# A change to a kernel

A Trainium2 kernel in raw Bass. Each change is traced through the code before it is run; then its result is given, and at the end why.

## The inputs

From the reference program:

~~~python
D_MODEL = 1024
BATCH = 1
SEQ = 256
DEPTH = 2
MIX_WIDTH = D_MODEL
SSD_HEADS = 8
SSD_HEAD_DIM = 64
SSD_INNER = SSD_HEADS * SSD_HEAD_DIM
SSD_GROUPS = 2
SSD_STATE = 128
SSD_CONV = 4
SSD_CHUNK = 256
SSD_XBC = SSD_INNER + 2 * SSD_GROUPS * SSD_STATE
SC_HEADS = 4
SC_HEAD_DIM = 64
SC_WIDTH = SC_HEADS * SC_HEAD_DIM
SC_CONV = 3
NSA_HEADS = 4
NSA_HEAD_DIM = 64
NSA_WIDTH = NSA_HEADS * NSA_HEAD_DIM
NSA_KV = NSA_HEAD_DIM
CMP_BLOCK = 32
CMP_STRIDE = 16
CMP_HIDDEN = 128
SEL_BLOCK = 64
SEL_TOPK = 16
SEL_LOCAL = 2
WINDOW = 512
Q_BLOCK = 128
ROPE_THETA = 10000.0
D_FF = 2752
FFN_CONV = 3
EPS = 1e-6
NEG = -1e30
FORCE = 1e9
IN_SIZES = (SSD_INNER, SSD_XBC, SSD_HEADS, SC_WIDTH, SC_WIDTH, SC_WIDTH, NSA_WIDTH,
            NSA_KV, NSA_KV, NSA_KV, NSA_KV, NSA_KV, NSA_KV, 3 * NSA_HEADS)
N_IN = sum(IN_SIZES)
GRID_W = 64
CTX_LEN = 256
N_MIXERS = 4
N_MOD = 9
D_FF_2 = 2816
ROPE_BASE = 10000.0
ROPE_DIM = 64
NEG_INF = -1e30
MLA_HEADS = 8
MLA_Q_RANK = 512
MLA_NOPE = 128
def setup_inputs(seed=0):
    out = dict(first_inputs(seed))
    for name, value in second_inputs(seed + 1).items():
        if name != "x":
            out[name + "_2"] = value
    return out
def setup_inputs(seed=0):
    import zlib
    import numpy as np
    out = dict(_drawn_inputs(seed))
    spreads = {}
    factors = {'ssd_d': 5.875,
     'ssd_norm_w': 3.509,
     'cmp_k_pos': 8.0,
     'cmp_v_pos': 8.0,
     'ffn_norm_w': 3.17,
     'ffn_conv_b': 3.16,
     'final_norm_w': 2.776,
     'mod_b_2': 2.872,
     'norm_g_2': 8.0,
     'final_norm_g_2': 2.802,
     'mla_q_norm_2': 8.0,
     'mla_kv_norm_2': 8.0,
     'swa_sink_2': 8.0}
    for name, (base, spread) in spreads.items():
        noise = np.random.default_rng([zlib.crc32(name.encode()), seed]).standard_normal(out[name].shape)
        drawn = base * np.exp(spread * noise) if base else spread * noise
        out[name] = jnp.asarray(drawn.astype(out[name].dtype))
    for name, factor in factors.items():
        out[name] = (out[name] * factor).astype(out[name].dtype)
    return out
~~~

## The kernel

This version passes the check below. Parts that the changes do not touch are left out, as marked.

~~~python
from contextlib import ExitStack
import concourse.bass as bass
import numpy as np
from concourse import mybir
F32 = mybir.dt.float32
F32R = mybir.dt.float32r
ALU = mybir.AluOpType
ACT = mybir.ActivationFunctionType
AXX = mybir.AxisListType.X
P = 128
DM = 1024
KD = DM // P
T = 256
EPS = 1e-6
NEG = -1e30
LAYERS = 2
# ... lines 17 to 21 left out
FF1_UP = [f"l{_l}_up" for _l in range(LAYERS)]
CMP_BLOCK, CMP_STRIDE, N_CMP = 32, 16, 15
TM = HEADS + 64 + 64 + 12
U_KCVC, U_VCKC, U_KS, U_KW, U_Q, U_SCB, U_SCC, U_SCH, U_XBC, U_Z, U_TILES = 0, 1, 2, 3, 4, 6, 8, 10, 12, 20, 24
PAD = 3
UW = PAD + T
# ... lines 28 to 37 left out
MOD_PANELS = LAYERS * N_MOD * DM // MODW
MOD_FIRST, MOD_COUNT = {"mod": 0}, {"mod": MOD_PANELS}
CHUNKS = LAYERS * N_MOD * KD
STAGES = []
for _l in range(LAYERS):
# ... lines 43 to 59 left out
THIN_DOWN = [f"l{_l}_down" for _l in range(LAYERS)]
# ... lines 61 to 90 left out
for _l in range(LAYERS):
    WHOLE_AFTER[f"l{_l}_in", IN_ORDER[6]] = [(f"l{_l}_cmp", n) for n in range(2)]
STREAM = ([(name, count, width, True) for name, count, width in STAGES] + [("mod", MOD_PANELS, KD * MODW, False)]
          + [(f"l{l}_cmp", 2, PANEL, False) for l in range(LAYERS)] + [(f"mla_pair{p}", 2, PAIR_W, False) for p in range(4)])
# ... lines 95 to 107 left out
for _k, (_name, _n, _) in enumerate(ORDER):
# ... lines 109 to 112 left out
NORMS = (([whole_norm(KD), whole_norm(4), whole_norm(KD)] * LAYERS)[1:] + [whole_norm(KD, T, 2 * T), whole_norm(KD, 0, 2 * T)]
         + [BY_STREAM, whole_norm(2, 0, 2 * T), whole_norm(4, 0, 2 * T)] + [BY_STREAM] * 3 + [whole_norm(KD)] * 2)
def table(widths):
    out, at = {}, 0
# ... lines 117 to 120 left out
PARAMS, PARAM_W = table(
    [(f"{n}{l}", w) for l in range(LAYERS) for n, w in (
# ... lines 123 to 125 left out
    + [("final1", KD), ("cond", KD * 2), ("mod_norm", LAYERS * 3 * KD), ("mod_b", LAYERS * N_MOD * KD),
       ("final2", KD), ("q_norm", 4), ("kv_norm", 2), ("sink", SWA_HEADS)])
CONSTS, CONST_W = table([("ident", P), ("tri", 2 * T), ("rot", P), ("cos1", T), ("sin1", T), ("cos2", T), ("sin2", T),
# ... lines 129 to 132 left out
        self.at = {}
    def take(self, name, n):
        base = self.at.get(name, 0)
        self.at[name] = base + n
        return base
class Chain:
    def __init__(self, eng, sem):
        self.eng, self.sem, self.n = eng, sem, 0
    def __call__(self, ins):
        self.n += 1
        ins.then_inc(self.sem, 1)
        self.eng.wait_ge(self.sem, self.n)
# ... lines 145 to 160 left out
    at = KD * P if (name, n) == raws_of(name, 1)[-1] and name.endswith("_in") else 0
# ... lines 162 to 166 left out
ENTERED = {at: i + 1 for i, at in enumerate(ENTERED)}
# ... lines 168 to 173 left out
def two_blocks(nc, xT, ctxT, params_d, consts_d, weights, out_d):
    ctx = ExitStack()
    with ctx:
# ... lines 177 to 185 left out
        def S(name):
            if name not in sems:
                sems[name] = ctx.enter_context(nc.semaphore(name))
            return sems[name]
# ... lines 190 to 195 left out
        h_wide = [sb(f"h_{n}", [P, KD, 2 * T], F32R, at=H + 16384 * i) for i, n in enumerate(("hi", "lo"))]
        h_thin = [sb(f"hx_{n}", [P, KD, T], F32R, at=H + 8192 * i) for i, n in enumerate(("hi", "lo"))]
        raw_in = [sb(f"raw_{n}", [P, KD - 1, RAW_W], F32R, at=H + 16384 + 7232 * i) for i, n in enumerate(("hi", "lo"))]
# ... lines 199 to 215 left out
        modT = sb("modT", [P, LAYERS * N_MOD * KD, 2])
# ... lines 217 to 234 left out
        decays = [sb(f"decays{i}", [P, 2, 384], at=H + at) for i, at in enumerate((16384, 29696))]
# ... lines 236 to 243 left out
        raw_end = [sb(f"raw_end_{n}", [P, RAW_W], F32R, at=A + 6144 + 2048 * i) for i, n in enumerate(("hi", "lo"))]
        cond_diag = sb("cond_diag", [P, 2, 512], at=A + 4096)
        cva = sb("cva", [P, 2, 2, T], at=H)
        raw_last = [sb(f"raw_last_{n}", [P, T], F32R, at=H + 4096 + 1024 * i) for i, n in enumerate(("hi", "lo"))]
# ... lines 248 to 260 left out
        bank = [ctx.enter_context(nc.psum_tensor(f"bank{b}", [P, 512], F32)) for b in range(8)]
# ... lines 262 to 264 left out
        def con(name, a=0, b=None):
            at, w = CONSTS[name]
            return consts[:, at + a:at + (w if b is None else b)]
# ... lines 268 to 271 left out
        ident = con("ident")
        U, at = region(0, U_TILES, UW)
        xc, at = region(at, 8, T)
        xdt, at = region(at, 2, INNER)
        yss = U[:, 0:4, PAD:UW]
        nsa_y = U[:, 4:6, PAD:UW]
        krq, at = region(at, 4, T)
        tm, at = region(at, 2, TM)
        acsT, at = region(at, T)
        nPCT, at = region(at, 2, P)
        lat_hi = sb("lat_hi", [P, 6, 512], F32R, at=M)
        lat_lo = [sb(f"lat_lo{i}", [P, 3, 512], F32R, at=H + 16384 * i + 10240) for i in range(2)]
        key_rope, at = region(6 * 512, 512)
# ... lines 285 to 295 left out
        sq_q, at = region(KD * 2 * T, 8, T)
        sq_qrot, at = region(at, 8, T)
        sq_k, at = region(at, SWA_KV, 512)
        sq_v, at = region(at, 4, T)
# ... lines 300 to 305 left out
        def lat_unit(u):
            p, b = u // 4, u % 4
            return p, b, slice(b * P, (b + 1) * P), 512 if b < 2 else T
        def h_of(N):
            return h_wide if N > T else h_thin
        def raw_of(k, shifted=False):
            if k == KD - 1:
                return raw_end if shifted else raw_last
            return [x[:, k, :] for x in raw_in]
        def hidden(half, N):
            return half[:, :].rearrange("p (n t) -> p n t", t=N)
        def mod(l, c, k, s):
            q = (l * N_MOD + c) * KD + k
            return modT[:, q, s:s + 1]
        def ctx_scaled(k):
            return sil[:, k % 2, k // 2 % 2 * T:k // 2 % 2 * T + T]
        def part_bank(m, s):
            return bank[6] if (m, s) == (KD - 2, 1) else bank[4] if s else bank[4 + m % 2]
        mla_out_bank = bank[2][:, :]
        swa_out_bank = bank[0][:, 0:T]
        def out_bank(m):
            return bank[(0, 2, 3, 4, 5, 6, 0, 2)[m]]
        def token_sum(b):
            return bank[7][:, 4 * b:4 * b + 4]
        rstd_spread = bank[7][:, T:2 * T]
        def head_sum(b):
            return bank[1][:, 4 * b:4 * b + 4]
        head_rstd = bank[1][:, T:2 * T]
        def in_bank(j):
            return bank[(j + 1) % 2 if j < 9 else 0]
        halves = (slice(0, 64), slice(64, P))
        def compressed(u):
            return bank[1][:, 0:2 * N_CMP] if u else bank[2][:, T:T + 2 * N_CMP]
        def nsa_unit(u):
            i, b = u // 2, u % 2
# ... lines 341 to 346 stand in the diff
        @block.sync
        def _(sp):
            for q in (0, 2, 3):
                sp.dma_start(res[:, 2 * q:2 * q + 2, 0:T], xT[:, 2 * q:2 * q + 2, :]).then_inc(S(f"x_in{q}"), 16)
            sp.sem_inc(S("raw_free"), RAW)
            for k, (name, n, width) in enumerate(ORDER):
                if (name, n) == ("l0_in", IN_ORDER[3]):
                    sp.dma_start(params[:, KD:PARAM_W], params_d[:, KD:PARAM_W]).then_inc(S("params_in"), 16)
                if (name, n) == ("l0_in", IN_ORDER[4]):
                    sp.dma_start(consts[:, P:CONST_W], consts_d[:, P:CONST_W]).then_inc(S("consts_in"), 16)
                if (name, n) == ("l0_out", 0):
                    sp.dma_start(res[:, :, T:2 * T], ctxT).then_inc(S("ctx_in"), 16)
                sp.wait_ge(S("raw_free"), k + 1)
                slot = raw_slot(name, n)
                src = weights[name][n]
                if name == "mod":
                    src = weights[name][n * P:(n + 1) * P].rearrange("q p k -> q (p k)")
                begin = FRONT_HALVES[0][1] if k == 0 else 0
                if begin:
                    sp.dma_start(raw[slot][:, 0:begin], src[:, 0:begin]).then_inc(S("front_landed"), 16)
                sp.dma_start(raw[slot][:, begin:width], src[:, begin:width]).then_inc(S(f"landed{slot}"), 16)
            for i in range(KD // 2):
                sp.wait_ge(S("final_out"), 2 * i + 2)
                sp.dma_start(out_d[:, 2 * i:2 * i + 2, :], normed_f[:, 2 * i:2 * i + 2, 0:T]).then_inc(S("stored"), 16)
            sp.wait_ge(S("stored"), 16 * (KD // 2))
        @block.gpsimd
        def _(pool):
            for n in inv:
                nc.gpsimd.memset(inv[n][:, :], 1.0 / n).then_inc(S("fills"), 1)
            nc.gpsimd.memset(eps[:, :], EPS).then_inc(S("fills"), 1)
            nc.gpsimd.memset(eps_squared[:, :], EPS * EPS).then_inc(S("fills"), 1)
            def short_products(l):
                pool.wait_ge(S("in_scaled"), 8 * l + 7)
                pool.wait_ge(S("in_evac"), 10 * l + 10)
                for t in range(2):
                    cc = U[:, U_SCC + t, PAD:UW]
                    nc.gpsimd.tensor_tensor(cc, cc, U[:, U_SCH + t, PAD:UW], ALU.mult).then_inc(S("short_prod"), 1)
# ... lines 384 to 389 left out
            for i, (squares, adds, a, b) in enumerate(NORMS):
# ... lines 391 to 398 left out
                if i % 3 == 0 and i // 3 < LAYERS:
# ... lines 400 to 402 left out
        def _(pe):
            tally = Tally()
            take = tally.take
            def mm(out, lhsT, rhs, start, stop):
                return nc.tensor.matmul(out, lhsT, rhs, start=start, stop=stop, skip_group_check=True)
# ... lines 408 to 435 left out
            def cols(w, a, n=P):
                return both(w, slice(None), slice(a, a + n))
# ... lines 438 to 488 left out
            def norm_by_stream():
# ... lines 490 to 492 left out
                def one(s):
                    at = slice(s * T, (s + 1) * T)
# ... lines 495 to 523 left out
            def first_panels(name, order, ready, sums, sums_at=4):
                ws = {}
                for s in order:
                    at = slice(s * T, (s + 1) * T)
                    for n in range(2):
                        for k in range(KD):
# ... lines 530 to 533 left out
                            for half in range(2):
                                last = mm3(bank[2 * n + half][:, at], cols(ws[n], (half * KD + k) * P),
                                           both(h_wide, slice(None), k, at), k == 0, k == KD - 1)
# ... lines 537 to 540 left out
            def project_by_stream(name, ready):
# ... lines 542 to 544 left out
                for n in range(KD // 2):
                    w = panel(name, n)
                    for s, at in ((0, slice(0, T)), (1, slice(T, 2 * T))) if n == KD // 2 - 1 else ((0, slice(0, 2 * T)),):
                        for t in range(2):
# ... lines 549 to 554 left out
                            for k in range(0 if m else MLA_OUT_BEGUN, KD):
                                if m == 0:
                                    ready(k)
                                last = mm3(o[:, at], cols(w, (t * KD + k) * P), both(h, slice(None), k, at),
# ... lines 559 to 566 left out
            def down_by_stream(name, mid_base):
# ... lines 568 to 570 left out
                def tile(m, w, k, at, s=0):
                    return mm3(part_bank(m, s)[:, at], cols(w, k * P), both(f, slice(None), k, at), k == 0, k == HALF_FF - 1)
                ws = []
                for m in range(KD):
# ... lines 575 to 577 left out
                    for k in range(HALF_FF):
                        if m == 0 and k in (0, HALF_FF - 1):
                            pe.wait_ge(S("ff_mid"), mid_base + HALF_FF - (0 if k else 1))
                        last = tile(m, ws[m], k, slice(0, 2 * T if m < KD - 2 else T))
                    last.then_inc(S("panels_used" if m < KD - 2 else "part_done"), 1)
                for m in (KD - 2, KD - 1):
                    if m == KD - 1:
                        pe.wait_ge(S("res_done"), b + KD - 1)
                    for k in range(HALF_FF):
                        last = tile(m, ws[m], k, slice(T, 2 * T), 1)
# ... lines 588 to 591 left out
            def project(name, N, ready):
                b = take("res_done", KD)
                h = h_of(N)
                for n in range(KD // 2):
                    w = panel(name, n)
                    for t in range(2):
# ... lines 598 to 600 left out
                        for k in range(0 if m else SWA_OUT_BEGUN, KD):
                            if m == 0:
                                ready(k)
                            last = mm3(bank[4 + t][:, 0:N] if m else swa_out_bank, cols(w, (t * KD + k) * P),
                                       both(h, slice(None), k), k == 0, k == KD - 1)
                        last.then_inc(S("panels_used" if t else "half_panel"), 1)
            def down(name, N, mid_base):
# ... lines 608 to 611 left out
                for n in [panel_at(name, step) for step in range(KD * per)]:
# ... lines 613 to 616 left out
                    for k in range(HALF_FF):
# ... lines 618 to 622 left out
                        else:
                            last = mm3(bank[4 + m % 2][:, 0:N], cols(w, k * P), both(f, slice(None), at), *edges)
                    last.then_inc(S("panels_used"), 1)
            def up(name, count, N, sem, ready=None, first=0):
                b = take(sem, count)
                h = h_of(N)
                for n in range(first, count):
                    w = panel(name, n)
                    if n >= 2:
                        pe.wait_ge(S(sem), b + n - 1)
                    for half in range(2):
                        o = bank[2 * (n % 2) + half][:, 0:N]
                        for k in range(KD):
                            if ready and n == half == 0:
                                ready(k)
                            last = mm3(o, cols(w, (half * KD + k) * P), both(h, slice(None), k), k == 0, k == KD - 1)
# ... lines 639 to 694 left out
            def mixers(l):
# ... lines 696 to 698 left out
                e = take("in_evac", 10)
# ... lines 700 to 703 left out
                for k in range(KD):
# ... lines 705 to 709 left out
                    for tb in range(2):
                        o, x = bank[2 + tb][:, 0:T], both(h, slice(None), k, slice(tb * P, (tb + 1) * P))
# ... lines 712 to 741 left out
                    if l == 0:
                        pe.wait_ge(S("cond_diag"), 4 * i + 4)
                        if i == 0:
                            pe.wait_ge(S("rstd_kept"), 1)
                        else:
                            pe.wait_ge(S("cond_act"), i)
                        mm(bank[7][:, :], inv[1024][:, :], cond_diag[:, i % 2, :], True, True).then_inc(S("cond_spread"), 1)
                held = {}
                def taken(i):
                    if 3 <= i < 10 or i == 11:
                        pe.wait_ge(S("in_scaled"), q + (i - 2 if i < 10 else 8))
                    else:
                        pe.wait_ge(S("in_evac"), e + min(i, 9) + 1)
                def in_steps(a, b):
                    for i in range(a, b):
                        j, t, k = i // 16, i // 8 % 2, i % 8
                        if t == k == 0:
                            held[0] = panel(L + "_in", IN_ORDER[j])
                            if j >= 3:
                                taken(j - 1 if j > 9 else j - 2)
                        last = mm3(in_bank(j)[:, t * T:(t + 1) * T], cols(held[0], (t * KD + k) * P),
                                   both(h, slice(None), k), k == 0, k == KD - 1)
                        if t and k == KD - 1:
                            last.then_inc(S("panels_used"), 1)
                in_steps(32, 34)
                if l == 0:
                    pe.wait_ge(S("ident_in"), 16)
                spread_rstd(l)
                in_steps(34, 42)
                spread_condition(0)
                in_steps(42, 50)
# ... lines 773 to 782 stand in the diff
                a = dtw[:, 7, :].rearrange("p (b h) -> p b h", b=2)
                d = take("dt_ready", 1)
                pe.wait_ge(S("dt_ready"), d + 1)
                tri = con("tri").rearrange("p (b t) -> p b t", b=2)
                mm(bank[5][:, 0:HEADS], tri[:, 0, 0:P], a[:, 0, :], True, True)
                mm(bank[5][:, 8:16], tri[:, 0, P:T], a[:, 0, :], True, False)
                mm(bank[5][:, 8:16], tri[:, 1, P:T], a[:, 1, :], False, True)
                for at in (0, 32):
                    mm(bank[5][at:at + HEADS, T:2 * T], a[:, 0, :], tri[:, 0, :], True, False)
                for at in (0, 32):
                    last = mm(bank[5][at:at + HEADS, T:2 * T], a[:, 1, :], tri[:, 1, :], False, True)
                last.then_inc(S("cumulated"), 1)
                in_steps(72, 80)
                spread_condition(3)
                in_steps(80, 96)
                tk = take("tpos_ready", 1)
                pe.wait_ge(S("tpos_ready"), tk + 1)
                pe.wait_ge(S("raw_free"), RAW_AT[L + "_cmp", 0] + RAW)
                ws = [whole(L + "_cmp", c) for c in range(2)]
                for i in range(CMP_BLOCK // 2):
                    for c in range(2):
                        rows, at = 64 * c + 32 * (i % 2), (16 * c + i) * N_CMP
                        last = mm(bank[6][rows:rows + 32, 0:P], tpos[:, at:at + 32], ws[c][:, i * P:(i + 1) * P], i < 2, i >= 14)
                        if i == 15:
                            last.then_inc(S("raw_free"), 1)
                x, d, n0 = 8 * l, 4 * l, 4 * l
                def scores(u):
                    i, _, qs, W = nsa_unit(u)
                    if u == 0:
                        pe.wait_ge(S("kv_ready"), l + 1)
                    else:
# ... lines 814 to 816 left out
                    for r in range(2):
                        for h2, rows in enumerate(halves):
                            mm(bank[2 + h2][:, r * W:(r + 1) * W], krq[rows, 2 + i, qs], krq[rows, r ^ h2, 0:W], True, True)
                    mm(compressed(u), krq[:, 2 + i, qs], kc[:, :, :].rearrange("p h n -> p (h n)"), True,
# ... lines 821 to 845 left out
                def spread(t):
# ... lines 847 to 852 left out
                    for h2, at in enumerate((0, 32)):
# ... lines 854 to 856 left out
                def head_pair(t):
# ... lines 858 to 861 left out
                    for kb, to, at in ((0, slice(0, T), slice(0, T)), (1, slice(P, T), slice(T, 384))):
                        for h2, rows in enumerate(halves):
                            hh = 2 * t + h2
                            last = mm(o[rows, to], xdt[:, kb, hh * 64:(hh + 1) * 64], p[:, h2, at], kb == 0, kb == 1)
# ... lines 866 to 883 left out
                def product(u):
# ... lines 885 to 887 left out
                    for h2, rows in enumerate(halves):
                        mm(o[rows, 0:P], vc[:, :], nPCT[0:N_CMP, h2, :], True, False)
                    for c in range(2 * b + 2):
                        branch, kb = divmod(c, b + 1)
                        for h2, rows in enumerate(halves):
                            last = mm(o[rows, 0:P], tm[:, kb, 8 + 64 * branch:72 + 64 * branch],
# ... lines 894 to 898 left out
                def out_part(n, ks):
                    for t in range(2):
                        for k in ks:
# ... lines 902 to 906 left out
                            last = mm3(out_bank(2 * n + t)[:, 0:T], cols(ws[n], (t * KD + k) * P), both(h, slice(None), k),
# ... lines 908 to 968 left out
            for l in range(LAYERS):
                mixers(l)
                ffn1_raw(l)
                if l == LAYERS - 1:
# ... lines 973 to 978 left out
            for i, n in ((2, 1), (3, 3)):
                w = panel("mla_down", n)
                pe.wait_ge(S("lat_evac"), i - 1)
                for t in range(2 if n < 3 else 1):
                    for k in range(KD):
                        last = mm3(bank[2 * (i % 2) + t][:, :], cols(w, (t * KD + k) * P), both(h, slice(None), k),
# ... lines 985 to 990 left out
            for b4 in range(4):
                blk = slice(b4 * P, (b4 + 1) * P)
# ... lines 993 to 996 left out
            mm(bank[4][:, 0:T], con("rot"), key_rope[:, 0:T], True, True).then_inc(S("rotated"), 1)
# ... lines 998 to 1014 left out
            def pair_keys(p):
# ... lines 1016 to 1022 left out
                for t in range(2, 4):
                    tile_free(p, t)
                    for tb in range(2):
                        b4 = 2 * (t - 2) + tb
                        o, blk = pair_bank(p, t)[:, tb * T:(tb + 1) * T], slice(b4 * P, (b4 + 1) * P)
# ... lines 1028 to 1041 left out
            def pair_rot(p):
                _, qr, _, _, _ = pairs[p % 2]
                pe.wait_ge(S("pair_evac"), 7 * p + 7)
                mm(rot_bank(p)[:, 0:T], con("rot"), qr[:, 0:T], True, True).then_inc(S("pair_rot"), 1)
            def lat_scores(u):
# ... lines 1047 to 1054 left out
                if b < 2:
                    for h2, rows in enumerate(halves):
                        mm(bank[h2][:, 0:T], qrot[rows, q], key_rope[rows, 0:T], False, False)
                for h2, rows in enumerate(halves):
                    last = mm(bank[h2][:, W - T:W], qr[rows, q], key_rope[rows, T:2 * T], False, True)
# ... lines 1060 to 1083 left out
            def mla_out_begin(a, b):
                w = panel("mla_o", 0)
                for k in range(a, b):
                    mla_out_ready(k)
                    mm3(mla_out_bank, cols(w, k * P), both(h, slice(None), k), k == 0, False)
# ... lines 1089 to 1110 left out
            def rotate(g):
                if g >= 2:
                    pe.wait_ge(S("swa_rope"), g - 1)
                for t in range(2):
                    turn = mm(bank[4 + g % 2][:, t * T:(t + 1) * T], con("rot"),
                              sq_q[:, 2 * g + t, :] if g < 4 else sq_k[:, 2 * t, 0:T], True, True)
                turn.then_inc(S("swa_rot"), 1)
            def swa_scores(u):
# ... lines 1119 to 1126 left out
                for a, x in ((0, sq_qrot), (T, sq_q)):
                    for h2, rows in enumerate(heads):
                        last = mm(bank[2 * (u % 2) + h2][:, a:a + T], x[rows, i, q],
                                  sq_k[rows, i // 4 * 2 + (i // 2 % 2 ^ h2), a:a + T], True, True)
                last.then_inc(S("swa_scored"), 1)
            for n in range(7):
# ... lines 1133 to 1135 left out
                if n == 0:
                    for k in range(KD):
# ... lines 1138 to 1140 left out
                        for t in range(2):
                            last = mm3(bank[0][:, t * T:(t + 1) * T], cols(w, (t * KD + k) * P),
                                       both(h, slice(None), k, slice(0, T)), k == t == 0, k == KD - 1)
                        if k == 4:
                            sums(1)
                for t in range(2) if n else ():
                    if n < 4:
                        for k in range(KD):
                            if n == 1 and t == 0 and k == KD // 2:
                                panel("swa_qkv", n)
                            last = mm3(bank[n % 2][:, t * T:(t + 1) * T], cols(w, (t * KD + k) * P),
                                       both(h, slice(None), k, slice(0, T)), k == 0, k == KD - 1)
                    elif n < 6:
                        if t:
                            continue
                        for k in range(KD):
                            if n == 4:
                                ready(1, k)
                            last = mm3(bank[2 * (n % 2)][:, :], cols(w, k * P), both(h, slice(None), k),
                                       k == 0, k == KD - 1)
                    else:
                        for tb in range(2):
# ... lines 1163 to 1168 left out
                            for k in range(KD):
# ... lines 1170 to 1172 left out
                                last = mm3(bank[6 + t][:, tb * T:(tb + 1) * T],
                                           both(h, slice(None), k, slice(c * P, (c + 1) * P)), cols(w, k * T, T),
# ... lines 1175 to 1188 left out
            def swa_products(u):
# ... lines 1190 to 1195 left out
                for c in range(4):
                    for h2, rows in enumerate(heads):
                        last = mm(bank[6 + u % 2][rows, 0:P], sq_v[:, c, i // 2 * 64:(i // 2 + 1) * 64],
# ... lines 1199 to 1202 left out
            def swa_out_begin(a, b):
                w = panel("swa_o", 0)
                for k in range(a, b):
                    swa_out_ready(k)
                    mm3(swa_out_bank, cols(w, k * P), both(h_thin, slice(None), k), k == 0, False)
# ... lines 1208 to 1221 left out
            norm_by_token(LAYERS, 0)
        @block.scalar
        def _(act):
# ... lines 1225 to 1277 left out
            def second_high(i):
                part, half = divmod(i, 2)
                s = half_slot("l1_in", 1)
                if part == 0:
# ... lines 1282 to 1284 left out
                    at = slice(half * KD // 2 * P, (half + 1) * KD // 2 * P)
                    run(w_hi[s][:, at], raw[raw_slot("l1_in", 1)][:, at], ACT.Copy)
                else:
                    if half == 0:
                        act.wait_ge(S(f"landed{raw_slot('l1_in', 2)}"), landed_value("l1_in", 2))
                    ks = slice(half * KD // 2, (half + 1) * KD // 2)
# ... lines 1291 to 1333 left out
            def enter(after, tools, shift, first=True, x_done=None, c_half=None):
                _, part, root = tools
                b = take("norm_scaled", 2 * KD)
                def tile(n):
                    s, k = divmod(n, KD)
                    at = slice(s * T, (s + 1) * T)
# ... lines 1340 to 1374 left out
            def first_input():
                slot, s = raw_slot("l0_in", 0), half_slot("l0_in", 0)
                for i in range(4):
# ... lines 1378 to 1382 left out
                    at = slice(*FRONT[i])
# ... lines 1384 to 1418 left out
            def ffn1(l, after):
# ... lines 1420 to 1425 left out
                if l == LAYERS - 1:
# ... lines 1427 to 1440 left out
                def tile(n, ahead):
# ... lines 1442 to 1455 left out
                    if l == LAYERS - 1 and 12 <= n < 12 + KD:
# ... lines 1457 to 1462 left out
                if l < LAYERS - 1:
# ... lines 1464 to 1533 left out
            def mixers(l):
                L = f"l{l}"
                if l == 0:
                    first_input()
                    high("l0_in", 1)
                    take("norm_sum", 1)
                sums = take("norm_sum", 0)
                q = take("in_scaled", 8)
                e = take("in_evac", 10)
                x = take("xbc_conv", 8)
                def evacuate(j):
                    n = IN_ORDER[j]
                    src = in_bank(j)[:, :].rearrange("p (a t) -> p a t", a=2)
                    u = U[:, 2 * n - 2:2 * n, PAD:UW]
                    if 3 <= j < 9:
                        act.wait_ge(S("in_scaled"), q + j - 2)
                    else:
                        panel_done(L + "_in", n)
                    if j == 0:
                        act.wait_ge(S("rstd_ready"), l + 1)
                        for tb in range(2):
                            last = run(tm[:, tb, :], bank[2 + tb][:, 0:TM], ACT.Identity, scale=rstd[:, tb:tb + 1])
                    elif j == 1:
                        last = run(U[:, U_KCVC:U_KS + 1:2, PAD:UW], src, ACT.Copy)
                    elif j in (7, 8):
                        last = run(u, u, ACT.Silu)
                    elif j in (2, 10):
                        last = run(u, src, ACT.Copy)
                    else:
                        for t in range(2):
                            p = 2 * (j - 3) + t
# ... lines 1565 to 1570 stand in the diff
                    act.wait_ge(S("xbc_conv"), x + t + 1)
                    run(xc[:, t, :], xc[:, t, :], ACT.Silu).then_inc(S("xbc_ready"), 1)
                def conditions(first, end):
                    for i in range(first, end if l == 0 else first):
                        if i >= 8 and i % 4 == 0:
                            act.wait_ge(S("cond_spread"), i // 4 - 1)
                        run(cond_diag[:, i // 4 % 2, i % 4 * P:(i % 4 + 1) * P], ident, ACT.Copy,
                            scale=par("cond", i, i + 1)).then_inc(S("cond_diag"), 1)
                def condition(i):
                    if l == 0:
                        rows = cond[:, :, :].rearrange("p s (q k) -> p s q k", k=KD)
                        act.wait_ge(S("cond_spread"), i + 1)
                        for j in range(4):
                            k, s = divmod(4 * i + j, 2)
                            last = run(rows[:, s, :, k], bank[7][:, j * P:(j + 1) * P], ACT.Silu, scale=float(DM))
                        last.then_inc(S("cond_act"), 1)
                ahead(0)
                root_by_token(sums)
                evacuate(0)
                if l == 0:
                    act.wait_ge(S("params_in"), 16)
                    act.wait_ge(S("ident_in"), 16)
                conditions(0, 8)
                act.wait_ge(S("dt_raw"), l + 1)
                run(dtw[:, 1, :], dtw[:, 0, :], ACT.Exp, scale=-1.0).then_inc(S("dt_exp"), 1)
                run(gate[:, :, :], tm[:, :, 136:148], ACT.Exp, scale=-1.0).then_inc(S("dt_exp"), 1)
                run(ea[:, :], par(f"a_log{l}"), ACT.Exp).then_inc(S("dt_exp"), 1)
                evacuate(1)
                ahead(1)
                condition(0)
                conditions(8, 12)
# ... lines 1602 to 1663 left out
                def out(u):
                    i, _, qs, _ = nsa_unit(u)
                    act.wait_ge(S("nsa_prod"), n0 + u + 1)
                    run(nsa_y[:, i, qs], bank[6 + u % 2][:, 0:P], ACT.Copy).then_inc(S("nsa_out"), 1)
# ... lines 1668 to 1711 left out
                for at, i in enumerate((1, 0)):
# ... lines 1713 to 1729 left out
            for l in range(LAYERS):
                mixers(l)
                ffn1(l, f"l{l + 1}_in" if l + 1 < LAYERS else "m0a_up0")
# ... lines 1733 to 1882 left out
        def _(dve):
# ... lines 1884 to 1895 left out
            def front_low(name, i):
# ... lines 1897 to 1902 left out
                s, at = half_slot(name, 0), slice(*FRONT_HALVES[i])
# ... lines 1904 to 2001 left out
            def enter(after, gate_of, gain, shift, landed, first=True, x_done=None, c_half=None):
# ... lines 2003 to 2005 left out
                def add(k, s):
                    at = slice(s * T, (s + 1) * T)
# ... lines 2008 to 2013 left out
                def scaled(n):
                    s, k = divmod(n, KD)
                    at = slice(s * T, (s + 1) * T)
                    V.scalar_tensor_tensor(normed_f[:, k, at], res[:, k, at], gain(k, s), rstd[:, at], ALU.mult,
                                           ALU.mult).then_inc(S("norm_scaled"), 1)
                def split_low(n):
                    s, k = divmod(n, KD)
                    at = slice(s * T, (s + 1) * T)
# ... lines 2022 to 2059 left out
            def normed(K, N, src, dst, gain, sem):
                rms(K, N)
                for k in range(K):
                    V.scalar_tensor_tensor(dst(k), src(k), gain(k), rstd[:, 0:N], ALU.mult,
                                           ALU.mult).then_inc(S(sem), 1)
# ... lines 2065 to 2102 left out
            def ffn1(l, after):
# ... lines 2104 to 2174 left out
                if l < LAYERS - 1:
# ... lines 2176 to 2178 left out
            def down_to_streams(name, after):
# ... lines 2180 to 2183 left out
                def split_low(n):
                    k, at = n % KD, slice(T, 2 * T) if n < KD else slice(0, T)
# ... lines 2186 to 2317 left out
            def rope(out, x, rot, cos, sin, n, sem, work):
# ... lines 2319 to 2321 left out
                link(V.tensor_tensor(r, rot, s, ALU.mult))
                x2 = work[:, 1, 0:n * T].rearrange("p (a t) -> p a t", a=n)
                link(V.tensor_tensor(x2, x, c, ALU.mult))
                V.tensor_tensor(out, r, x2, ALU.add).then_inc(S(sem), 1)
                dve.wait_ge(S(sem), take(sem, 1) + 1)
            def mixers(l):
# ... lines 2328 to 2330 left out
                else:
                    second_input(KD - 1)
                low(f"l{l}_in", 1)
                e, scaled = take("in_evac", 10), take("in_scaled", 8)
                roots = take("rms_done", 1)
                dve.wait_ge(S("rms_done"), roots + 1)
                V.reciprocal(rstd[:, 0:2], rstd[:, 0:2]).then_inc(S("rstd_ready"), 1)
                dve.wait_ge(S("norm_split"), split_done)
                V.memset(tpos[:, CMP_BLOCK * N_CMP:], 0.0)
                link(V.memset(U[:, U_SCC:U_Z, 0:PAD], 0.0))
                ex, x, z, z2, p, dt = (dtw[:, i, :] for i in (1, 2, 3, 4, 5, 6))
                def dt_biased():
                    dve.wait_ge(S("in_evac"), e + 1)
                    b2 = par(f"dt_bias{l}").unsqueeze(1).to_broadcast([P, 2, HEADS])
                    link(V.tensor_tensor(x.rearrange("p (b h) -> p b h", b=2), tm[:, :, 0:HEADS], b2, ALU.add))
                    V.scalar_tensor_tensor(dtw[:, 0, :], x, -1.0, x, ALU.mult, ALU.max).then_inc(S("dt_raw"), 1)
                def dt_soft():
                    dve.wait_ge(S("dt_exp"), 3 * l + 3)
                    link(V.tensor_scalar(z, ex, 2.0, None, ALU.add))
                    link(V.reciprocal(z, z))
                    link(V.tensor_tensor(z, z, ex, ALU.mult))
                    link(V.tensor_tensor(z2, z, z, ALU.mult))
                    link(V.tensor_scalar(p, z2, 1.0 / 17, None, ALU.mult))
                    for c in (15, 13, 11, 9, 7, 5, 3):
                        link(V.scalar_tensor_tensor(p, p, 1.0 / c, z2, ALU.add, ALU.mult))
                    link(V.scalar_tensor_tensor(p, p, 1.0, z, ALU.add, ALU.mult))
                    link(V.tensor_scalar(x, x, 0.0, None, ALU.max))
                    link(V.scalar_tensor_tensor(dt, p, 2.0, x, ALU.mult, ALU.add))
                    e2 = ea[:, :].unsqueeze(1).to_broadcast([P, 2, HEADS])
                    V.scalar_tensor_tensor(dtw[:, 7, :].rearrange("p (b h) -> p b h", b=2),
                                           dt.rearrange("p (b h) -> p b h", b=2), -1.0, e2, ALU.mult,
# ... lines 2362 to 2369 stand in the diff
                    xs = ropet[:, 1, :].rearrange("p (a t) -> p a t", a=2)
                    V.tensor_tensor(rs, r, sin, ALU.mult)
                    link(V.tensor_tensor(xs, x, cos, ALU.mult))
                    return rs, xs
                def turning():
                    dve.wait_ge(S("consts_in"), 16)
# ... lines 2376 to 2386 stand in the diff
                        V.tensor_tensor(pick[:, :, :], parts[:, :, 0, 0:N_CMP], parts[:, :, 1, 0:N_CMP], ALU.add)
                    low_rows, high_rows = halves
                    V.tensor_tensor(kvr[low_rows, :], rs[low_rows, 0, :], xs[low_rows, 0, :], ALU.add)
                    V.tensor_tensor(kvr[high_rows, 0:T - 1], rs[low_rows, 0, 1:T], xs[low_rows, 0, 1:T], ALU.add)
                    V.tensor_tensor(kvv[low_rows, :], U[high_rows, U_KCVC, PAD:UW], rstd_of[high_rows, :], ALU.mult)
                    V.tensor_tensor(kvv[high_rows, 0:T - 1], U[high_rows, U_KCVC, PAD + 1:UW], rstd_of[high_rows, 1:T],
                                    ALU.mult)
                    return rs, xs
                def key_tiles(rs, xs):
                    low_rows, high_rows = halves
                    V.tensor_tensor(krq[:, 0, :], rs[:, 1, :], xs[:, 1, :], ALU.add)
                    V.tensor_tensor(krq[low_rows, 1, :], rs[high_rows, 1, :], xs[high_rows, 1, :], ALU.add)
                    link(V.tensor_tensor(krq[high_rows, 1, :], rs[low_rows, 1, :], xs[low_rows, 1, :], ALU.add))
                    for c, kv in enumerate((kvr, kvv)):
                        tok = kv[:, :].rearrange("p (n j) -> p j n", j=CMP_STRIDE)
                        for half in range(2):
                            i = slice(8 * half, 8 * half + 8)
                            ps = par(f"pos{l}", 16 * c, 16 * c + 16)[:, i].unsqueeze(2).to_broadcast([P, 8, N_CMP])
                            ins = V.tensor_tensor(tpos_of[:, c, i, :], tok[:, 0:CMP_STRIDE:2, half:half + N_CMP], ps,
                                                  ALU.add)
                    ins.then_inc(S("tpos_ready"), 1)
                def conv(t):
                    dve.wait_ge(S("in_evac"), e + 4 + t // 2)
                    c = xc[:, t, :]
                    w = par(f"conv_w{l}", 4 * t, 4 * t + 4)
                    u = U[:, U_XBC + t, :]
                    link(V.scalar_tensor_tensor(c, u[:, 2:2 + T], w[:, 2:3], c, ALU.mult, ALU.add))
                    link(V.scalar_tensor_tensor(c, u[:, 1:1 + T], w[:, 1:2], c, ALU.mult, ALU.add))
                    V.scalar_tensor_tensor(c, u[:, 0:T], w[:, 0:1], c, ALU.mult, ALU.add).then_inc(S("xbc_conv"), 1)
                def short_conv(t):
                    cc = U[:, U_SCC + t, :]
# ... lines 2418 to 2423 left out
                def short_gate(t):
                    dve.wait_ge(S("in_scaled"), scaled + 8)
                    V.tensor_tensor(sct[:, t, :], sct[:, t, :], U[:, U_SCB + t, PAD:UW], ALU.mult).then_inc(S("sc_ready"), 1)
# ... lines 2427 to 2431 left out
                def scale_in(j):
# ... lines 2433 to 2435 left out
                    V.tensor_tensor(U[:, 2 * n - 2:2 * n, PAD:UW], in_bank(j)[:, :].rearrange("p (a t) -> p a t", a=2), x,
# ... lines 2437 to 2452 left out
                rs, xs = keys()
                in_low(5)
                scale_in(3)
                key_tiles(rs, xs)
# ... lines 2457 to 2474 left out
                for h2, rows in enumerate(halves):
                    V.tensor_copy(kc[rows, h2, :], bank[6][rows, 160:160 + N_CMP])
# ... lines 2477 to 2484 left out
                causal = con("causal").rearrange("p (b t) -> p b t", b=2)
                cadd = con("cmp_add").rearrange("p (b t) -> p b t", b=2)
                keep = con("cmp_keep").rearrange("p (b t) -> p b t", b=2)
                tri = con("tri").rearrange("p (b t) -> p b t", b=2)
# ... lines 2489 to 2530 left out
                def out(t):
                    dve.wait_ge(S("ssd_y"), d + t + 1)
                    if t == 2:
                        dve.wait_ge(S("in_evac"), e + 9)
                    link(V.scalar_tensor_tensor(yss[:, t, :], xc[:, t, :], par(f"d_skip{l}", t, t + 1),
                                                bank[6 + t % 2][:, 0:T], ALU.mult, ALU.add))
                    V.tensor_tensor(yss[:, t, :], yss[:, t, :], U[:, U_Z + t, PAD:UW], ALU.mult).then_inc(S("ssd_out"), 1)
# ... lines 2538 to 2589 left out
                def y_low(k):
                    dve.wait_ge(S("ssd_high"), y2 + k + 1)
                    V.tensor_tensor(h_thin[1][:, k, :], yss[:, k, :], h_thin[0][:, k, :].bitcast(F32),
                                    ALU.subtract).then_inc(S("mixed"), 1)
                scale_y(0)
                mixed_low(1)
                scale_y(1)
                y_low(0)
                scale_y(2)
                y_low(1)
                scale_y(3)
                y_low(2)
                y_low(3)
                mixed_low(3)
                low(f"l{l}_out", 1)
                project_raw(f"l{l}_out", f"l{l}_up", lambda k: par(f"ffn_norm{l}", k, k + 1), at=out_bank)
            for l in range(LAYERS):
                mixers(l)
                ffn1(l, f"l{l + 1}_in" if l + 1 < LAYERS else "m0a_up0")
            ffn2_wide("m0a", 0, 2, "mla_down", (0, 3))
            low("mla_down", 1)
            normed(2, 2 * T, lambda k: lat[:, 4 + k, :], lambda k: lat[:, 4 + k, :],
                   lambda k: par("kv_norm", k, k + 1), "lat_normed")
            low("mla_down", 3)
            low("mla_pair0", 1)
            panel_done("mla_down", 3)
            def latent_split(k, hi, n, sem):
                dve.wait_ge(S(hi), n + 1)
                V.tensor_tensor(latent_low(k), lat[:, k, :], lat_hi[:, k, :].bitcast(F32), ALU.subtract).then_inc(S(sem), 1)
            for k in range(2):
                latent_split(4 + k, "kv_high", k, "kv_low")
# ... lines 2621 to 2627 stand in the diff
            link(V.reciprocal(q_scale[:, 0, :], q_scale[:, 0, :]))
            V.tensor_scalar(q_scale[:, 1, :], q_scale[:, 0, :], 192 ** -0.5, None, ALU.mult)
            V.tensor_scalar(q_scale[:, 2, :], q_scale[:, 0, :], -(192 ** -0.5), None, ALU.mult)
            link(V.memset(sq_sum[:, :], 0.0))
            def pair_rope(p):
                qn, qr, qrot, kn, vv = pairs[p % 2]
                dve.wait_ge(S("pair_rot"), p + 1)
                rope(qrot.unsqueeze(1), qr[:, 0:T].unsqueeze(1), rot_bank(p)[:, 0:T].unsqueeze(1), con("cos2"),
                     con("sin2"), 1, "pair_rope", sq)
            def lat_max(u):
                _, b, _, W = lat_unit(u)
                dve.wait_ge(S("lat_scored"), u + 1)
                s = stat[:, u % 2, :]
                for h2 in range(2):
                    ins = V.tensor_tensor_reduce(latP[:, u % 2, h2, 0:W], bank[h2][:, 0:W], sq_sum[:, 0:W], 1.0, -3e38,
                                                 ALU.add, ALU.max, s[:, h2:h2 + 1])
                link(ins)
                V.tensor_scalar(s[:, 2:4], s[:, 0:2], q_scale[:, 2, b:b + 1], None, ALU.mult).then_inc(S("lat_max"), 1)
            def lat_probs(u):
                W = lat_unit(u)[3]
                dve.wait_ge(S("lat_exp"), 2 * u + 2)
                s = stat[:, u % 2, :]
                link(V.reciprocal(s[:, 6:8], s[:, 4:6]))
                for h2 in range(2):
                    p = latP[:, u % 2, h2, 0:W]
                    V.tensor_scalar(p, p, s[:, 6 + h2:7 + h2], None, ALU.mult).then_inc(S("lat_probs"), 1)
            def lat_low(u):
                p, _, q, _ = lat_unit(u)
                dve.wait_ge(S("lat_high"), u + 1)
                V.tensor_tensor(h_wide[1][:, 2 * p:2 * p + 2, q], bank[6 + u % 2][:, 0:T].rearrange("p (h t) -> p h t", h=2),
                                h_wide[0][:, 2 * p:2 * p + 2, q].bitcast(F32), ALU.subtract).then_inc(S("lat_low"), 1)
# ... lines 2659 to 2693 left out
            def swa_rope(g):
                dve.wait_ge(S("swa_rot"), g + 1)
                rot = bank[4 + g % 2][:, :].rearrange("p (a t) -> p a t", a=2)
                rope(sq_qrot[:, 2 * g:2 * g + 2, :], sq_q[:, 2 * g:2 * g + 2, :], rot, con("cos2"), con("sin2"), 2,
                     "swa_rope", swr)
            def swa_keys():
# ... lines 2700 to 2705 left out
                rot = bank[4][:, :].rearrange("p (a t) -> p a t", a=2)
                rs, xs = (swr[:, i, :].rearrange("p (a t) -> p a t", a=2) for i in range(2))
                V.tensor_tensor(rs, rot, con("sin2").unsqueeze(1).to_broadcast([P, 2, T]), ALU.mult)
                link(V.tensor_tensor(xs, plain[:, :, 0:T], con("cos2").unsqueeze(1).to_broadcast([P, 2, T]), ALU.mult))
                V.tensor_tensor(swapped[low_rows, :, 0:T], rs[high_rows, :, :], xs[high_rows, :, :], ALU.add)
                V.tensor_tensor(swapped[high_rows, :, 0:T], rs[low_rows, :, :], xs[low_rows, :, :], ALU.add)
                V.tensor_tensor(plain[:, :, 0:T], rs, xs, ALU.add).then_inc(S("swa_rope"), 1)
# ... lines 2713 to 2716 left out
            window = con("window").rearrange("p (b t) -> p b t", b=2)
# ... lines 2718 to 2763 left out
            rms_by_token(LAYERS)
# ... lines 2765 to 2786 left out
def constants():
    c = np.zeros((P, CONST_W), np.float32)
    def put(name, v):
        at, w = CONSTS[name]
# ... lines 2791 to 2796 left out
    put("rot", (i[:, None] ^ 32) == i[None, :])
# ... lines 2798 to 2818 left out
def kernel(**inputs):
# ... lines 2820 to 2824 left out
        at, w = PARAMS[name]
        par[:v.shape[0], at:at + w] = v.reshape(v.shape[0], -1)
    def rows(v):
        return np.broadcast_to(v, (P,) + v.shape)
    w = {}
    mods = a["mod_w_2"].reshape(LAYERS, KD, P, N_MOD * DM // MODW, MODW).transpose(0, 3, 2, 1, 4).reshape(
# ... lines 2831 to 2833 left out
    for l in range(LAYERS):
# ... lines 2835 to 2851 left out
        put(f"dt_bias{l}", rows(a["ssd_dt_bias"][l]))
        put(f"a_log{l}", rows(a["ssd_a_log"][l]))
# ... lines 2854 to 2863 left out
        for j, s in enumerate("ab"):
# ... lines 2865 to 2881 left out
    put("sink", rows(a["swa_sink_2"][0]))
# ... lines 2883 to 2917 left out
~~~

## The check

Each version is built for the chip and then run in the instruction-level simulator with its race detector on. The run must end, and the outputs must be finite and agree with the reference within bounds. A version can fail by a data race, a semaphore race, a deadlock, NaN or inf, wrong values, a read of memory that it has not written, or a refusal by the build. The simulator fills memory that was never written with NaN and refuses most reads of bytes that still belong to an earlier tile. The race detector takes semaphore waits and drains, with what follows from them, as order. Queue order serves between TensorE's matmuls and transposes, except in the row-tile case below; on another engine it does not order a compute instruction's write after an earlier compute instruction's read, whatever the distance. It also counts as data races, when nothing orders them, two engines on one PSUM bank and 32-partition quadrant, reads included; two matmuls from different row tiles of one tiling mode into one bank and quadrant; and two Pool instructions in which different Q7 cores both read or both write the same 16 partitions, the cores being counted from each operand's start partition. A wait on an engine's compute instruction covers its earlier compute instructions. Most reads of SBUF or PSUM bytes last written under another tensor's name are refused, padding included.

## Change 1, to the kernel above

~~~diff
--- before.py
+++ after.py
@@ -341,6 +341,10 @@
             return i, b, slice(b * P, (b + 1) * P), (b + 1) * P
         def swa_unit(u):
             return u // 2, u % 2, slice(u % 2 * P, (u % 2 + 1) * P), halves
+        def swapped_rows(queue, out, x, sem):
+            for to in range(4):
+                a, b = slice(32 * to, 32 * to + 32), slice(32 * (to ^ 1), 32 * (to ^ 1) + 32)
+                queue.dma_start(out(a), x(b)).then_inc(S(sem), 16)
         def streams(n):
             return [(s, s * T) for s in range(n // T)]
         block = ctx.enter_context(nc.Block())
@@ -773,10 +777,6 @@
                 spread_condition(1)
                 in_steps(50, 56)
                 pe.wait_ge(S("consts_in"), 16)
-                pe.wait_ge(S("in_evac"), e + 3)
-                for i, t in enumerate((U_KCVC, U_KS, U_Q, U_Q + 1)):
-                    last = mm(bank[2 + i // 2][:, (i % 2) * T:(i % 2 + 1) * T], con("rot"), U[:, t, PAD:UW], True, True)
-                last.then_inc(S("rotated"), 1)
                 in_steps(56, 64)
                 spread_condition(2)
                 in_steps(64, 72)
@@ -1565,6 +1565,12 @@
                             last = run(xc[:, p, :], u[:, t, :], ACT.Identity, scale=par(f"conv_w{l}", 4 * p + 3, 4 * p + 4),
                                        bias=par(f"conv_b{l}", p, p + 1))
                     last.then_inc(S("in_evac"), 1)
+                    if j in (1, 2):
+                        act.wait_ge(S("in_evac"), e + j + 1)
+                        to = 2 * j - 2
+                        swapped_rows(act, lambda rows: krq[rows, to:to + 2, :],
+                                     lambda rows: U[rows, U_KCVC:U_KS + 1:2, PAD:UW] if j == 1 else U[rows, U_Q:U_Q + 2, PAD:UW],
+                                     f"in_swapped{j}")
                 def ahead(j):
                     high(*((L + "_in", IN_ORDER[j + 2]) if j + 2 < IN_PANELS else (L + "_out", j + 2 - IN_PANELS)))
                 def silu_xbc(t):
@@ -2362,8 +2368,8 @@
                                            ALU.mult).then_inc(S("dt_ready"), 1)
                     link(V.tensor_scalar(gate[:, :, :], gate[:, :, :], 1.0, None, ALU.add))
                     link(V.reciprocal(gate[:, :, :], gate[:, :, :]))
-                def turned(x, bank_at):
-                    r = bank[bank_at][:, :].rearrange("p (a t) -> p a t", a=2)
+                def turned(x, at):
+                    r = krq[:, at:at + 2, :]
                     sin = turns[:, 0, :].unsqueeze(1).to_broadcast([P, 2, T])
                     cos = turns[:, 1, :].unsqueeze(1).to_broadcast([P, 2, T])
                     rs = ropet[:, 0, :].rearrange("p (a t) -> p a t", a=2)
@@ -2376,11 +2382,12 @@
                     V.tensor_tensor(turns[:, 0, :], con("sin1"), rstd_of, ALU.mult)
                     link(V.tensor_tensor(turns[:, 1, :], con("cos1"), rstd_of, ALU.mult))
                 def queries():
-                    rs, xs = turned(U[:, U_Q:U_Q + 2, PAD:UW], 3)
+                    dve.wait_ge(S("in_swapped2"), 64 * (l + 1))
+                    rs, xs = turned(U[:, U_Q:U_Q + 2, PAD:UW], 2)
                     link(V.tensor_tensor(krq[:, 2:4, :], rs, xs, ALU.add))
                 def keys():
-                    dve.wait_ge(S("rotated"), l + 1)
-                    rs, xs = turned(U[:, U_KCVC:U_KS + 1:2, PAD:UW], 2)
+                    dve.wait_ge(S("in_swapped1"), 64 * (l + 1))
+                    rs, xs = turned(U[:, U_KCVC:U_KS + 1:2, PAD:UW], 0)
                     if l == 0:
                         parts = ident.rearrange("p (c j n) -> p c j n", c=2, j=2)
                         V.memset(kc[:, :, :], 0.0)
@@ -2621,7 +2628,7 @@
             low("mla_pair0", 0)
             for k in range(4):
                 latent_split(k, "q_high", k, "q_low")
-            dve.wait_ge(S("rotated"), LAYERS + 1)
+            dve.wait_ge(S("rotated"), 1)
             rope(key_rope[:, 0:T].unsqueeze(1), key_rope[:, 0:T].unsqueeze(1), bank[4][:, 0:T].unsqueeze(1), con("cos2"),
                  con("sin2"), 1, "key_rope", sq)
             dve.wait_ge(S("rms_done"), take("rms_done", 1) + 1)
~~~

### Trace

1. The hunks in diff order.
- A helper `swapped_rows` issues four DMAs of 32 rows each, with 16 on a semaphore per DMA.
- PE loses the wait `in_evac >= e + 3`, four `rot` matmuls into banks 2 and 3, and one `rotated` increment per layer.
- ACT, after panels j = 1 and 2, waits on its own `in_evac` and issues DMAs from `U` into `krq[:, 0:2]` or `krq[:, 2:4]`, on `in_swapped1` or `in_swapped2`.
- `turned` reads `krq` in SBUF instead of a bank.
- `queries` and `keys` wait for 64 * (l + 1) on the new semaphores.
- The later wait on `rotated` drops from `LAYERS + 1` to 1.

2. Does the DMA compute the same permutation? `put("rot", (i[:, None] ^ 32) == i[None, :])` makes matmul row m equal x[m ^ 32]. In the helper, to=0 writes rows 0:32 from 32:64, to=1 writes 32:64 from 0:32, to=2 writes 64:96 from 96:128, and to=3 writes 96:128 from 64:96. That is m ^ 32 in all four quadrants, without signs, as before. The values agree.

3. Are the shapes and tiles right? For j=1, `to = 0`: the destination is [32, 2, 256], and the source `U[rows, 0:3:2, 3:259]` is [32, 2, 256] from tiles 0 and 2. The old loop put U_KCVC and U_KS in bank 2 halves 0 and 1, and `keys` now reads `krq[:, 0:2]`. For j=2, `to = 2`: U[4:6] goes to krq[2:4]; the old bank 3 held U_Q and U_Q+1, and `queries` reads at=2. The lambdas are called inside the helper at once, so `to` and `j` are current. The innermost run is contiguous, partitions come from dim 0 only, and both views come from the same region family, so no cast appears. A plain copy on the ACT queue is the HWDGE form that the Trainium skill allows in its DMA page.

4. Is the DMA source complete? Evacuation j=1 writes `U[:, U_KCVC:U_KS + 1:2, PAD:UW]` and `last.then_inc(S("in_evac"), 1)` brings the count to e + 2. `act.wait_ge(S("in_evac"), e + j + 1)` is e + 2 for j=1 and e + 3 for j=2. In layer 0 these are 2 and 3; in layer 1, with e=10, they are 12 and 13. ACT's write is therefore complete before issue. Is j=2 really the query panel? The old PE code waited e + 3 before reading KCVC, KS, Q and Q+1; j=0 fills `tm` and j=1 fills KCVC and KS, so j=2 has to fill Q. All columns PAD:UW are covered.

5. Can the new semaphore be passed early? Four DMAs share one, 16 each, and the wait is for the full 64, then 128. The Trainium skill on why a DMA increments by 16 warns against intermediate counts with DMAs sharing a semaphore; here only the complete sum is awaited. Layer 1's DMAs cannot fill layer 0's 64: layer 1's `evacuate(0)` waits `rstd_ready >= 2`, which DVE gives after its layer 0 waits. The count closes.

6. Can DVE overwrite `krq` while reading it? In `keys`, `rs = r * sin` reads krq[0:2], then `link(V.tensor_tensor(xs, ...))` waits on a later DVE instruction, which covers the earlier one. `key_tiles` writes krq[:, 0] and krq[:, 1] after that. In `queries`, the same link stands before the write to krq[:, 2:4]. The neighbour DMA for j=2 touches only tiles 2 and 3, which `key_tiles` does not write. No read and write are left unordered here.

7. Can the DMA write over live `krq` bytes? It now writes earlier than DVE did. Within the region, U takes words 0 to 6215, xc 6216 to 8263, xdt 8264 to 9287, and krq 9288 to 10311, so no mixer neighbour in that list is touched. Layer 0's PE score reads feed that layer's output, residual and next norm; ACT reaches layer 1's `evacuate(1)` only after `rstd_ready` for that norm. FFN users of these bytes likewise have to finish before the norm. The overlay lines are left out, but the printed dependence orders the feed-forward result before this point.

8. Are the DMA reads of `U` finished before reuse? U tiles 0 to 3 become `yss`, written by DVE after `keys` waited for `in_swapped1`. Tiles 4 and 5 become `nsa_y`, written by ACT after `nsa_prod`, which follows scores gated by `kv_ready`; these need the rotated queries, hence `in_swapped2`. The source reads are ordered before both overwrites.

9. What did the old `rotated` wait also carry to DVE? In layer 0 `keys` reads `ident`, which DVE gets no printed wait for there. The old `rotated` wait carried PE's `ident_in` wait. Now `act.wait_ge(S("ident_in"), 16)` stands before `evacuate(1)`, so `in_swapped1` carries it. `sin1` and `cos1` have DVE's own `consts_in` wait in `turning`. The reads of `U` by `xs`, `kvv` and the queries are covered through ACT's own `in_evac` waits. PE progress carried is less: through `panel_done` for j=1, not up to step 56. The buffers `kvr`, `kvv` and `ropet` have their placements left out, so an overlay on something PE reads in steps 32 to 56 cannot be checked.

10. Does PE lose protection on banks 2 and 3? Evacuation 0 reads them. `in_steps(64, 72)` begins j=4 and calls `taken(2)`, waiting `e + 3`; between the removed block and it, steps 56 to 63 use `in_bank(3)`, bank 0. The next printed users, `scores`, come after that wait and after `kv_ready`. DVE no longer reads these banks in `turned`, so that release requirement also vanishes. In j=3, `taken(1)` already waited e + 2 for bank reuse. This closes.

11. The remaining `rotated` count: the only printed increment left is the `key_rope` matmul, after both layers. The old value `LAYERS + 1` = 3 was two layer increments plus this one; 1 is exact. The wait can be met by nothing else.

12. Is there a cycle? ACT waits only for its own completed evacuations, and the DMAs need no PE or DVE action. DVE then waits for DMAs issued before ACT's later waits: `in_swapped1` follows `evacuate(1)`, `in_swapped2` follows `evacuate(2)`. The latter panel is produced by steps 32 to 48, which need, besides early evacuations and the condition exchange, the split panel and `spread_rstd`. No DVE query result is required for them. Operand legality: `turned` now has two SBUF inputs, `krq` and `turns`, both starting at partition 0.

13. Weighing: the riskiest new access is the DMA write to `krq` followed by DVE's read; `dve.wait_ge(S("in_swapped1"), 64 * (l + 1))` and its query counterpart close it, with the links closing the in-place update. What stays open is a hidden overlay or another unseen `rotated` wait, neither shown. The forecast is that the version passes.

Verdict before the run: it passes the check (chance of passing: 84 in 100).

### Result

The version passed the check. It also gave the right result on a Trainium2 chip.

## Why change 1 passed

A near version failed with a semaphore race:

~~~text
SemaphoreRace: DVE (I-19067) waits for semaphore $206 in_swapped >= 64, which can be met by Activation (I-16174) (incremented it to 16), Activation (I-16175) (incremented it to 32), Activation (I-16176) (incremented it to 48), Activation (I-16177) (incremented it to 64) and also by Activation (I-16194) (incremented it to 80), Activation (I-16195) (incremented it to 96), Activation (I-16196) (incremented it to 112), Activation (I-16197) (incremented it to 128): on hardware the wait may pass after either.
~~~

From that version to this one:

~~~diff
--- before.py
+++ after.py
@@ -1571,5 +1571,5 @@
                         swapped_rows(act, lambda rows: krq[rows, to:to + 2, :],
                                      lambda rows: U[rows, U_KCVC:U_KS + 1:2, PAD:UW] if j == 1 else U[rows, U_Q:U_Q + 2, PAD:UW],
-                                     "in_swapped")
+                                     f"in_swapped{j}")
                 def ahead(j):
                     high(*((L + "_in", IN_ORDER[j + 2]) if j + 2 < IN_PANELS else (L + "_out", j + 2 - IN_PANELS)))
@@ -2383,9 +2383,9 @@
                     link(V.tensor_tensor(turns[:, 1, :], con("cos1"), rstd_of, ALU.mult))
                 def queries():
-                    dve.wait_ge(S("in_swapped"), 128 * (l + 1))
+                    dve.wait_ge(S("in_swapped2"), 64 * (l + 1))
                     rs, xs = turned(U[:, U_Q:U_Q + 2, PAD:UW], 2)
                     link(V.tensor_tensor(krq[:, 2:4, :], rs, xs, ALU.add))
                 def keys():
-                    dve.wait_ge(S("in_swapped"), 128 * l + 64)
+                    dve.wait_ge(S("in_swapped1"), 64 * (l + 1))
                     rs, xs = turned(U[:, U_KCVC:U_KS + 1:2, PAD:UW], 0)
                     if l == 0:
~~~

The likeliest break is DVE's read of `krq`. Four DMAs fill tiles 0:2 for the keys, and four more fill tiles 2:4 for the queries. ACT issues the second four without waiting for DVE to pass its keys wait or for the first four to complete.

In the near version both groups raised `in_swapped`. The message says DVE's wait for 64 could be met by I-16174 to I-16177, and also by I-16194 to I-16197. The differing lines show the first group as the key tiles and the second as the query tiles. The Trainium skill's page on DMA gives the chip-side reason. A DMA's engines finish independently, so a later DMA's early increments can fill the count while an earlier DMA has not fully landed.

Here `f"in_swapped{j}"` gives each group its own semaphore, and `64 * (l + 1)` asks for the full 4 * 16 of each layer. Layer 1's group cannot count towards layer 0's wait, because `act.wait_ge(S("rstd_ready"), l + 1)` needs DVE's layer 1 increment.

On the source side, `act.wait_ge(S("in_evac"), e + j + 1)` completes ACT's write of `U` before the DMA reads it. Partition m receives m ^ 32, which is what the `rot` matmul gave. Removing two layer increments of `rotated` turns `LAYERS + 1` into 1.

The trace in hindsight. The forecast was right. Step 5 decided it: only the complete 64 is awaited, and layer 1 is held back by `rstd_ready`. It did not spell out that the key and query groups, unordered as they are, must not share a semaphore on which DVE waits for the key group's 64 alone, which is what the near version shows.

Step 12 is false in a number: "The latter panel is produced by steps 32 to 48". Since j = i // 16, panel j = 2 takes steps 32 to 47, and step 48 begins j = 3. The finding is unaffected.

Steps 7 and 9 rested on left-out overlay lines, step 8 on the left-out `kv_ready` producer, and step 11 on no unseen `rotated` increment or wait. The pass settles those doubts for the simulator, and the chip run gave the right result.

To carry over. When matmul results are replaced by several DMA groups that DVE awaits separately, check that no later group can raise the semaphore of an earlier group's wait unless it is ordered after that wait or after the earlier group's increments, and that each wait asks for the group's full sum.
